# Retuned pacing of queued and background work in the two FFN stages, with context loads merged into fewer, reordered DMAs

A Trainium2 kernel in Tile, reviewed for correctness before it was run.

## The reference

~~~python
import math
import jax, jax.numpy as jnp
from jax import lax
import numpy as np
D_MODEL = 1024
BATCH = 1
SEQ = 1024
DEPTH = 1
GRID_W = 64
CTX_LEN = 256
N_HEADS_M = 4
D_MLSTM = 1024
HEAD_DIM_M = D_MLSTM // N_HEADS_M
MLSTM_CHUNK = 128
CONV_W = 3
N_GROUPS_S = 4
D_SGU = 1024
GROUP_DIM_S = D_SGU // N_GROUPS_S
SGU_CHUNK = 128
D_FF = 2816
N_MOD = 9
POS_BASE = 10000.0
F_BIAS_LO = 3.0
F_BIAS_HI = 6.0
EPS = 1e-6
PROJ_SIZES = (D_MLSTM, D_MLSTM, D_MLSTM, 4 * N_HEADS_M, D_MLSTM, D_SGU, D_SGU, D_MODEL, D_MODEL)
N_STATE_PIECES = 4
D_PROJ = sum(PROJ_SIZES)
kernel_name = 'hybrid_mlstm_sgu_macaron_block'
def rmsnorm(x, g):
    x32 = x.astype(jnp.float32)
    y = x32 * lax.rsqrt(jnp.mean(x32 * x32, axis=-1, keepdims=True) + EPS)
    return (y * g.astype(jnp.float32)).astype(x.dtype)
def modulate(x, shift, scale):
    return x * (1.0 + scale[:, None, :]) + shift[:, None, :]
def ffn_sublayer(h, shift, scale, gate, g, w_in, w_out):
    hn = modulate(rmsnorm(h, g), shift, scale)
    a, b = jnp.split(hn @ w_in, 2, axis=-1)
    y = (jax.nn.silu(a) * b) @ w_out
    return h + 0.5 * gate[:, None, :] * y
def grid_pos_emb(rows):
    t = jnp.arange(rows * GRID_W)
    r = (t // GRID_W).astype(jnp.float32)
    col = (t % GRID_W).astype(jnp.float32)
    quarter = D_MODEL // 4
    freqs = jnp.exp(-math.log(POS_BASE) * jnp.arange(quarter, dtype=jnp.float32) / quarter)
    ar = r[:, None] * freqs
    ac = col[:, None] * freqs
    return jnp.concatenate([jnp.sin(ar), jnp.cos(ar), jnp.sin(ac), jnp.cos(ac)], axis=-1)
def split_cols(p, sizes):
    out = []
    off = 0
    for s in sizes:
        out.append(p[..., off:off + s])
        off += s
    return out
def project(h, shift, scale, g, w_in, sizes):
    hn = modulate(rmsnorm(h, g), shift, scale)
    return split_cols(hn @ w_in[:, :sum(sizes)], sizes)
def short_conv(x, w, b):
    pad = CONV_W // 2
    s = x.shape[1]
    xp = jnp.pad(x, ((0, 0), (pad, pad), (0, 0)))
    return sum(xp[:, j:j + s] * w[j] for j in range(CONV_W)) + b
def to_heads(t):
    b, s, _ = t.shape
    return t.reshape(b, s, N_HEADS_M, HEAD_DIM_M).transpose(0, 2, 1, 3).astype(jnp.float32)
def mlstm_prep(q, k, v, gates, conv_w, conv_b, b_gates):
    qk = jax.nn.silu(short_conv(jnp.concatenate([q, k], axis=-1), conv_w, conv_b))
    q, k = jnp.split(qk, 2, axis=-1)
    q = to_heads(q) * HEAD_DIM_M ** -0.5
    k = to_heads(k)
    v = to_heads(v)
    gt = jnp.moveaxis((gates + b_gates).astype(jnp.float32), -1, 1)
    nh = N_HEADS_M
    fwd = (gt[:, :nh], jax.nn.log_sigmoid(gt[:, nh:2 * nh]))
    bwd = (gt[:, 2 * nh:3 * nh], jax.nn.log_sigmoid(gt[:, 3 * nh:]))
    return q, k, v, fwd, bwd
def zero_state(bsz):
    return (jnp.zeros((bsz, N_HEADS_M, HEAD_DIM_M, HEAD_DIM_M), jnp.float32),
            jnp.zeros((bsz, N_HEADS_M, HEAD_DIM_M), jnp.float32),
            jnp.zeros((bsz, N_HEADS_M), jnp.float32))
def mlstm_scan(q, k, v, li, lf, state, reverse, emit):
    if reverse:
        q, k, v = jnp.flip(q, 2), jnp.flip(k, 2), jnp.flip(v, 2)
        li, lf = jnp.flip(li, 2), jnp.flip(lf, 2)
    bsz, nh, s, dh = q.shape
    nc = s // MLSTM_CHUNK
    def to_chunks(t):
        return jnp.moveaxis(t.reshape(t.shape[:2] + (nc, MLSTM_CHUNK) + t.shape[3:]), 2, 0)
    tri = jnp.tril(jnp.ones((MLSTM_CHUNK, MLSTM_CHUNK), dtype=bool))
    def body(carry, xs):
        c_st, n_st, m_st = carry
        qc, kc, vc, lic, lfc = xs
        b = jnp.cumsum(lfc, axis=-1)
        g = b[..., -1]
        w = g[..., None] - b + lic
        m_new = jnp.maximum(g + m_st, jnp.max(w, axis=-1))
        ws = jnp.exp(w - m_new[..., None])
        decay = jnp.exp(g + m_st - m_new)
        c_new = decay[..., None, None] * c_st + jnp.einsum('bhsv,bhsk->bhvk', vc * ws[..., None], kc)
        n_new = decay[..., None] * n_st + jnp.einsum('bhs,bhsk->bhk', ws, kc)
        if not emit:
            return (c_new, n_new, m_new), None
        dm = b[..., :, None] - b[..., None, :] + lic[..., None, :]
        dm = jnp.where(tri, dm, -jnp.inf)
        a = b + m_st[..., None]
        m_t = jnp.maximum(a, jnp.max(dm, axis=-1))
        s_ts = jnp.einsum('bhtk,bhsk->bhts', qc, kc) * jnp.exp(dm - m_t[..., None])
        inter = jnp.exp(a - m_t)
        num = jnp.einsum('bhts,bhsv->bhtv', s_ts, vc) + inter[..., None] * jnp.einsum('bhvk,bhtk->bhtv', c_st, qc)
        den = jnp.sum(s_ts, axis=-1) + inter * jnp.einsum('bhk,bhtk->bht', n_st, qc)
        h = num / jnp.maximum(jnp.abs(den), jnp.exp(-m_t))[..., None]
        return (c_new, n_new, m_new), h
    state, hs = lax.scan(body, state, (to_chunks(q), to_chunks(k), to_chunks(v), to_chunks(li), to_chunks(lf)))
    if not emit:
        return None, state
    h = jnp.moveaxis(hs, 0, 2).reshape(bsz, nh, s, dh)
    if reverse:
        h = jnp.flip(h, 2)
    return h, state
def head_layernorm(h, g):
    mu = jnp.mean(h, axis=-1, keepdims=True)
    hc = h - mu
    y = hc * lax.rsqrt(jnp.mean(hc * hc, axis=-1, keepdims=True) + EPS)
    bsz, nh, s, dh = h.shape
    return y.transpose(0, 2, 1, 3).reshape(bsz, s, nh * dh) * g.astype(jnp.float32)
def spatial_gating(u, v, g, w_s, b_s):
    bsz, s, _ = v.shape
    nc = s // SGU_CHUNK
    vn = rmsnorm(v, g).reshape(bsz, nc, SGU_CHUNK, N_GROUPS_S, GROUP_DIM_S)
    mixed = jnp.einsum('gts,bnsgc->bntgc', w_s, vn) + jnp.swapaxes(b_s, 0, 1)[:, :, None]
    return u * mixed.reshape(bsz, s, D_SGU)
def merge_branches(pieces, h_m, g_head, g_sgu, w_s, b_s, w_a, w_b, w_o):
    o, u, vs, ga, gb = pieces
    y_a = jax.nn.sigmoid(o) * head_layernorm(h_m, g_head).astype(o.dtype)
    y_b = spatial_gating(jax.nn.gelu(u), jax.nn.gelu(vs), g_sgu, w_s, b_s)
    mixed = jax.nn.sigmoid(ga) * (y_a @ w_a) + jax.nn.sigmoid(gb) * (y_b @ w_b)
    return mixed @ w_o
def setup_inputs(seed: int = 0) -> dict:
    key = jax.random.key(seed)
    ks = jax.random.split(key, 28)
    f32 = jnp.float32
    L = DEPTH
    def nrm(k, shape, s):
        return jax.random.normal(k, shape, f32) * s
    def gain(k, shape):
        return 1.0 + 0.05 * jax.random.normal(k, shape, f32)
    i_bias = nrm(ks[10], (L, 2, N_HEADS_M), 0.1)
    f_bias = jnp.linspace(F_BIAS_LO, F_BIAS_HI, N_HEADS_M, dtype=f32) + nrm(ks[11], (L, 2, N_HEADS_M), 0.1)
    return {
        'x': nrm(ks[0], (BATCH, SEQ, D_MODEL), 1.0),
        'c': nrm(ks[1], (BATCH, D_MODEL), 1.0),
        'ctx': nrm(ks[2], (BATCH, CTX_LEN, D_MODEL), 1.0),
        'c_ctx': nrm(ks[3], (D_MODEL,), 1.0),
        'w_ada': nrm(ks[4], (L, D_MODEL, N_MOD * D_MODEL), 0.5 * D_MODEL ** -0.5),
        'b_ada': nrm(ks[5], (L, N_MOD * D_MODEL), 0.01),
        'g_ffn1': gain(ks[6], (L, D_MODEL)),
        'w_ffn1_in': nrm(ks[7], (L, D_MODEL, 2 * D_FF), D_MODEL ** -0.5),
        'w_ffn1_out': nrm(ks[8], (L, D_FF, D_MODEL), D_FF ** -0.5),
        'g_mix': gain(ks[9], (L, D_MODEL)),
        'w_in': nrm(ks[12], (L, D_MODEL, D_PROJ), D_MODEL ** -0.5),
        'b_gates': jnp.stack([i_bias, f_bias], axis=2).reshape(L, 4 * N_HEADS_M),
        'conv_qk_w': nrm(ks[13], (L, CONV_W, 2 * D_MLSTM), CONV_W ** -0.5),
        'conv_qk_b': nrm(ks[14], (L, 2 * D_MLSTM), 0.01),
        'g_head': gain(ks[15], (L, D_MLSTM)),
        'g_sgu': gain(ks[16], (L, D_SGU)),
        'w_s': nrm(ks[17], (L, N_GROUPS_S, SGU_CHUNK, SGU_CHUNK), SGU_CHUNK ** -0.5),
        'b_s': 1.0 + nrm(ks[18], (L, N_GROUPS_S, SGU_CHUNK), 0.1),
        'w_branch_a': nrm(ks[19], (L, D_MLSTM, D_MODEL), D_MLSTM ** -0.5),
        'w_branch_b': nrm(ks[20], (L, D_SGU, D_MODEL), D_SGU ** -0.5),
        'w_out': nrm(ks[21], (L, D_MODEL, D_MODEL), D_MODEL ** -0.5),
        'g_ffn2': gain(ks[22], (L, D_MODEL)),
        'w_ffn2_in': nrm(ks[23], (L, D_MODEL, 2 * D_FF), D_MODEL ** -0.5),
        'w_ffn2_out': nrm(ks[24], (L, D_FF, D_MODEL), D_FF ** -0.5),
        'g_final': gain(ks[25], (D_MODEL,)),
    }
def reference(x, c, ctx, c_ctx, w_ada, b_ada, g_ffn1, w_ffn1_in, w_ffn1_out, g_mix, w_in, b_gates,
              conv_qk_w, conv_qk_b, g_head, g_sgu, w_s, b_s, w_branch_a, w_branch_b, w_out,
              g_ffn2, w_ffn2_in, w_ffn2_out, g_final):
    rows = x.shape[1] // GRID_W
    bsz = x.shape[0]
    h = x + grid_pos_emb(rows).astype(x.dtype)[None]
    hc = ctx
    for layer in range(DEPTH):
        is_last = layer == DEPTH - 1
        mods = jnp.split(jax.nn.silu(c) @ w_ada[layer] + b_ada[layer], N_MOD, axis=-1)
        mods_c = jnp.split(jax.nn.silu(c_ctx)[None] @ w_ada[layer] + b_ada[layer], N_MOD, axis=-1)
        h = ffn_sublayer(h, mods[0], mods[1], mods[2], g_ffn1[layer], w_ffn1_in[layer], w_ffn1_out[layer])
        hc = ffn_sublayer(hc, mods_c[0], mods_c[1], mods_c[2], g_ffn1[layer], w_ffn1_in[layer], w_ffn1_out[layer])
        p_lat = project(h, mods[3], mods[4], g_mix[layer], w_in[layer], PROJ_SIZES)
        ctx_sizes = PROJ_SIZES[:N_STATE_PIECES] if is_last else PROJ_SIZES
        p_ctx = project(hc, mods_c[3], mods_c[4], g_mix[layer], w_in[layer], ctx_sizes)
        q_l, k_l, v_l, gf_l, gb_l = mlstm_prep(*p_lat[:N_STATE_PIECES], conv_qk_w[layer], conv_qk_b[layer], b_gates[layer])
        q_c, k_c, v_c, gf_c, gb_c = mlstm_prep(*p_ctx[:N_STATE_PIECES], conv_qk_w[layer], conv_qk_b[layer], b_gates[layer])
        state0 = zero_state(bsz)
        hcf, st_f = mlstm_scan(q_c, k_c, v_c, gf_c[0], gf_c[1], state0, False, not is_last)
        hcb, st_b = mlstm_scan(q_c, k_c, v_c, gb_c[0], gb_c[1], state0, True, not is_last)
        hlf, _ = mlstm_scan(q_l, k_l, v_l, gf_l[0], gf_l[1], st_f, False, True)
        hlb, _ = mlstm_scan(q_l, k_l, v_l, gb_l[0], gb_l[1], st_b, True, True)
        y_lat = merge_branches(p_lat[N_STATE_PIECES:], hlf + hlb, g_head[layer], g_sgu[layer], w_s[layer], b_s[layer],
                               w_branch_a[layer], w_branch_b[layer], w_out[layer])
        h = h + mods[5][:, None, :] * y_lat
        if not is_last:
            y_ctx = merge_branches(p_ctx[N_STATE_PIECES:], hcf + hcb, g_head[layer], g_sgu[layer], w_s[layer], b_s[layer],
                                   w_branch_a[layer], w_branch_b[layer], w_out[layer])
            hc = hc + mods_c[5][:, None, :] * y_ctx
            hc = ffn_sublayer(hc, mods_c[6], mods_c[7], mods_c[8], g_ffn2[layer], w_ffn2_in[layer], w_ffn2_out[layer])
        h = ffn_sublayer(h, mods[6], mods[7], mods[8], g_ffn2[layer], w_ffn2_in[layer], w_ffn2_out[layer])
    return rmsnorm(h, g_final)
_drawn_inputs = setup_inputs
def setup_inputs(seed=0):
    import zlib
    import numpy as np
    out = dict(_drawn_inputs(seed))
    spreads = {}
    factors = {'ctx': 8.0,
     'c_ctx': 6.7,
     'b_ada': 7.727,
     'g_ffn1': 8.0,
     'g_mix': 5.962,
     'conv_qk_w': 63.08,
     'conv_qk_b': 64.0,
     'g_head': 64.0,
     'g_sgu': 8.0,
     'b_s': 6.049,
     'g_ffn2': 8.0}
    for name, (base, spread) in spreads.items():
        noise = np.random.default_rng([zlib.crc32(name.encode()), seed]).standard_normal(out[name].shape)
        drawn = base * np.exp(spread * noise) if base else spread * noise
        out[name] = __import__('jax').numpy.asarray(drawn.astype(out[name].dtype))
    for name, factor in factors.items():
        out[name] = (out[name] * factor).astype(out[name].dtype)
    return out
~~~

## The kernel before

This version passed the check below.

Parts that the change does not touch are left out, as marked.

~~~python
from collections import deque
from contextlib import ExitStack
import numpy as np
import concourse.bass as bass
import concourse.tile as tile
from concourse import mybir
F32 = mybir.dt.float32
F32R = mybir.dt.float32r
I32 = mybir.dt.int32
AF = mybir.ActivationFunctionType
ALU = mybir.AluOpType
PSUM = bass.MemoryType.PSUM
DRAM = bass.MemoryType.DRAM
D = 1024
SEQ = 1024
CTX = 256
DFF = 2816
NH = 4
HD = 256
NKT = D // 128
NF = DFF // 128
EPS = 1e-6
BIG = 1e30
NFP = NF // 2
VEC = {}
# ... lines 26 to 32 left out
NVEC = _o
COST = lambda f: getattr(f, 'cost', 512)
MODG = lambda d: d % 2 == 0
PSEQ = (1, 7, 2, 4, 5, 6, 3)
RSEQ = (1, 2, 7, 4, 6, 5, 3)
# ... lines 38 to 42 left out
def _build(ctx, tc, nc, a, out):
    V, S, G, T = nc.vector, nc.scalar, nc.gpsimd, nc.tensor
    def pool(name, **kw):
        return ctx.enter_context(tc.tile_pool(name=name, bufs=1, reuse_waits="tile", **kw))
# ... lines 47 to 51 left out
    hsp = dr.tile([2, NKT, 128, 512], F32, name="hsp")
    ybsp, yasp, osp, gasp, gbsp, mbsp = (dr.tile([2, NKT, 128, 512], F32, name=n)
                                         for n in ("ybsp", "yasp", "osp", "gasp", "gbsp", "mbsp"))
    ksp, qsp, vsp, vnsp = (dr.tile([8, 128, 1024], F32, name=n) for n in ("ksp", "qsp", "vsp", "vnsp"))
    kcsp = dr.tile([8, 128, 256], F32, name="kcsp")
    vcsp = dr.tile([2, 128, 1024], F32, name="vcsp")
    scr = dr.tile([2, 64, 2, 128], F32, name="scr")
    srow = dr.tile([2, NH, 2, 8, 128], F32, name="srow")
    vec = cp.tile([128, NVEC], F32, name="vec")
    nc.sync.dma_start(vec, a["vec"])
    cst = cp.tile([128, 5, 128], F32, name="cst")
# ... lines 63 to 65 left out
    ones = cp.tile([128, 128], F32, name="ones")
    G.memset(ones, 1.0)
    epst = cp.tile([128, 1], F32, name="epst")
# ... lines 69 to 75 left out
    def t2(name, dt=F32, shape=(128, 512)):
        return tp.tile(list(shape), dt, name=name, tag="t2", bufs=12)
    def mm_ps(name):
        return ps.tile([128, 512], F32, name=name, tag="mm", bufs=4)
    def sm_ps(name):
        return ps.tile([128, 512], F32, name=name, tag="sm", bufs=4)
    class Weights:
        def __init__(self, order, name):
            self.c = ExitStack()
            self.pool = self.c.enter_context(tc.tile_pool(name=name, bufs=1, reuse_waits="tile"))
# ... lines 86 to 89 left out
        def load(self):
            n, i, w = self.order.popleft()
            src = a[n][i]
            if self.n % 4 < 2:
                raw = self.pool.tile([128, w], F32, name="raw", tag="raw", bufs=2)
            else:
                raw = hnp.tile([128, w], F32, name="raw", tag="pg1", bufs=8)
            self.n += 1
            nc.sync.dma_start(raw, src)
            hl = self.pool.tile([128, 2, w], F32R, name="hl", tag="hl", bufs=3)
            split(hl, raw)
            self.ready.append((n, i, hl))
            self.held += 1
        def take(self, n, i):
            if not self.ready:
                self.load()
            n_, i_, hl = self.ready.popleft()
            assert (n, i) == (n_, i_)
            return hl
        def done(self, n=1):
            self.held -= n
            while self.order and self.held < 3:
                self.load()
    def split(hl, src):
        S.copy(hl[:, 0, :], src)
        V.tensor_sub(hl[:, 1, :], src, hl[:, 0, :].bitcast(F32))
    todo = deque()
    def nop():
        pass
    credit = [0]
    def pump(w):
        credit[0] = min(credit[0] + w, 512) if todo else 0
        while todo and credit[0] >= 512:
            f = todo.popleft()
            credit[0] -= COST(f)
            f()
    def flush():
        while todo:
            todo.popleft()()
    def mm3(pt, terms, first=True):
        n = len(terms) * 3
        i = 0
        for lh, ll, rh, rl in terms:
            for x, y in ((lh, rh), (lh, rl), (ll, rh)):
                T.matmul(pt, x, y, start=first and i == 0, stop=i == n - 1, skip_group_check=True)
# ... lines 135 to 140 left out
    def hnpage(tb, name):
        return hnp.tile([128, 2, 512], F32R, name=name, tag=f"pg{tb}", bufs=8)
    class Norm:
# ... lines 144 to 146 left out
        def sq(self, d, first=None):
            nt = self.nt
            if d == 0 if first is None else first:
                self.acc = t2("acc")
                S.activation(self.acc[:, :nt], self.h[d], AF.Square)
# ... lines 152 to 155 left out
        def sums(self, nj):
# ... lines 157 to 159 left out
            return p4
        def rstd(self):
            nj = self.nt // 128
            p4 = self.sums(nj)
            y = rsqrt(p4[:, :nj], nj, 1.0 / D, self.act)
            self.diag = t2("diag")
            for j in range(nj):
                V.tensor_scalar(self.diag[:, j * 128:(j + 1) * 128], ident, y[:, j:j + 1], None, ALU.mult)
        def bcast(self):
            rb = sm_ps("rb")
            T.matmul(rb[:, :self.nt], ones, self.diag[:, :self.nt], start=True, stop=True)
            self.rb = rb[:, :self.nt]
        def stat(self):
            for d in range(NKT):
                self.sq(d)
            self.rstd()
            self.bcast()
        def mod(self, d, sc, sh, hi, lo):
            t = t2("nt")[:, :self.nt]
# ... lines 179 to 183 left out
            else:
                S.activation(hi, t, AF.Identity, bias=sh[:, d:d + 1])
                V.scalar_tensor_tensor(lo, t, sh[:, d:d + 1], hi.bitcast(F32), ALU.add, ALU.subtract)
        def queue(self, sc, sh, pages, off=0, gap=(6, 4, 0), cost=512):
            todo.extend([nop] * gap[0] + [self.rstd] + [nop] * gap[1] + [self.bcast] + [nop] * gap[2])
            for d in range(NKT):
                def f(d=d):
                    pg = pages[d]
                    self.mod(d, sc, sh, pg[:, 0, off:off + self.nt], pg[:, 1, off:off + self.nt])
                f.cost = cost
                todo.append(f)
        def inplace(self, d, sc, sh):
            t = self.h[d]
            V.scalar_tensor_tensor(t, t, sc[:, d:d + 1], self.rb, ALU.mult, ALU.mult)
# ... lines 198 to 214 left out
    class Factors:
# ... lines 216 to 218 left out
        def put(self, alloc, p, k, src):
            pg = alloc(p)
            split(pg, src)
            self.pages.setdefault(p, {})[k] = pg
        def ready(self, p):
            return len(self.pages.get(p, ())) == 4
        def early(self, alloc, p, k):
            self.put(alloc, p, k, self.lo[k if p == 1 else k + 4])
        def late(self, alloc, half, pairs=False):
            x1, x2, y1, y2 = self.lo[:4], self.lo[4:], self.hi[:4], self.hi[4:]
            def sub(eng, dst, a_, b_):
# ... lines 230 to 247 left out
    SEQ = (1, 6, 5, 7, 2, 4, 3)
    HSEQ = (1, 2, 5, 6, 7, 4, 3)
    class Gate:
        def __init__(self, name, raw, ring, depth, sums, pairs, head):
            self.name, self.raw, self.ring, self.depth, self.sums, self.pairs = name, raw, ring, depth, sums, pairs
            fs = [f for kp in range(pairs) for f in (kp, kp + pairs)]
            self.head = fs[:head]
            self.steps = [(f, p) for p in HSEQ for f in self.head] + [(f, p) for f in fs[head:] for p in SEQ]
# ... lines 256 to 276 left out
        def load(self):
# ... lines 278 to 293 left out
            split(hl, src)
            self.ready.append((key, hl))
            self.held += 1
            if p == 3:
                del self.s[f]
        def prod(self, pt, f, p, pages, first):
# ... lines 300 to 302 left out
            for k in range(4):
                sl = slice(k * 128, (k + 1) * 128)
                for x, y in ((0, 0), (0, 1), (1, 0)):
                    T.matmul(pt, hl[:, x, sl], pages[p][k][:, y, :], start=first and i == 0, stop=i == 11,
                             skip_group_check=not first)
                    i += 1
                pump(512)
# ... lines 310 to 342 left out
        def out(self, f, lo, hi, store):
            kp = f % self.pairs
            if f < self.pairs:
                self.g[kp] = lo, hi
                store(1, kp, lo)
                return
            lo1, hi1 = self.g.pop(kp)
            mid = self.mid()
            def sub(d, x, y):
                return lambda: V.tensor_tensor(d, x, y, ALU.subtract)
            def st(p, t):
                return lambda: store(p, kp, t)
            for fn in (st(2, lo), sub(lo1, hi1, lo1), sub(hi1, hi, hi1), st(7, hi1), sub(mid, hi, lo1), st(3, hi),
                       st(5, lo1), sub(lo, lo, mid), st(4, lo), st(6, mid)):
                fn.cost = 1152
                todo.append(fn)
    OSEQ = (1, 2, 4, 7, 6, 5, 3)
    class Out:
        def __init__(self, name, raw, fsp, hlsp, graw, wring, gring, depth):
            self.name, self.raw, self.fsp, self.hlsp = name, raw, fsp, hlsp
            self.graw, self.wring, self.gring, self.depth = graw, wring, gring, depth
            self.order = deque((p, kp) for p in OSEQ for kp in range(NFP))
            self.rw = {}
            self.ready = deque()
# ... lines 367 to 369 left out
        def page(self, f):
            if f not in self.rw:
                self.rw[f] = self.raw(f)
                nc.sync.dma_start(self.rw[f], a[self.name][f])
            return self.rw[f][:, 0:512], self.rw[f][:, 512:1024]
        def load(self):
            p, kp = self.order.popleft()
            if p in self.hlsp:
                g = self.gring()
                nc.sync.dma_start(g.bitcast(F32), self.hlsp[p][kp])
            else:
                g = self.graw()
                nc.sync.dma_start(g, self.fsp[p][kp])
            if p in (1, 2):
                src = self.page(kp if p == 1 else kp + NFP)[0]
            else:
                a11, a21 = self.page(kp)
                a12, a22 = self.page(kp + NFP)
                if p == 7:
                    V.tensor_tensor(a21, a11, a21, ALU.subtract)
# ... lines 390 to 396 left out
            if p == 4:
                V.tensor_tensor(a22, a22, a21, ALU.add)
            if p not in self.hlsp:
                gr, g = g, self.gring()
                split(g, gr)
            self.ready.append((p, kp, w, g))
        def run(self, post, post3, last, tick, halves=1):
            for p in OSEQ:
                grp = p not in (2, 3)
                adbank[0] = mm_ps if p == 6 else sm_ps
                if grp:
                    pts = [(sm_ps if p in (4, 6) else mm_ps)("po") for _ in range(4)]
                def tile_(pt, kp, m, w, g, cs=slice(0, 512)):
                    sl = slice(m * 128, (m + 1) * 128)
                    for i, (x, y) in enumerate(((0, 0), (0, 1), (1, 0))):
                        T.matmul(pt[:, cs], w[:, x, sl], g[:, y, cs], start=grp and kp == 0 and i == 0,
                                 stop=kp == NFP - 1 and i == 2, skip_group_check=not grp)
                    pump(512 // halves)
                group = self.depth if p == 3 else 0
                for kp in range(NFP - group):
                    p_, kp_, w, g = self.ready.popleft()
                    assert (p, kp) == (p_, kp_)
                    for m, pt in enumerate(pts):
                        tile_(pt, kp, m, w, g)
                    self.fill()
                    if tick is not None and p not in (4, 7):
                        tick()
                for hx in range(halves if p == 3 else 0):
                    cs = slice(hx * 512 // halves, (hx + 1) * 512 // halves)
                    for m, pt in enumerate(pts):
                        for p_, kp_, w, g in list(self.ready)[:group]:
                            assert p_ == p
                            tile_(pt, kp_, m, w, g, cs)
                        post3(m, pt, hx, cs)
                if p != 3:
                    post(p, pts)
            last()
    HLP = (3, 5, 6)
    HEAD = 3
    warm = cp.tile([128, 1], F32, name="warm")
    fx = pool("fx", side="right")
    def fxpage(name, dt=F32R, shape=(128, 2, 512)):
        return fx.tile(list(shape), dt, name=name, tag="fx", bufs=12)
    def fpage(p):
        if p in (1, 2):
            return hnpage(0, "fa")
        return hnpage(1, "fb") if p in (5, 6) else fxpage("fc")
    xps = []
    def xpage(tag, name, shape=(128, 1024), dt=F32):
        if not xps:
            xps.append(pool("x"))
        return xps[0].tile(list(shape), dt, name=name, tag=tag, bufs=4)
    def rawpg(name="rawq"):
# ... lines 450 to 452 left out
    class Stage:
        def __init__(self, nm, w_in, ring2):
            self.nm, self.ring2, self.rg, self.n = nm, ring2, None, 0
            self.c, self.ch = ExitStack(), ExitStack()
            hp = self.ch.enter_context(tc.tile_pool(name="h" + nm, bufs=1, side="right", reuse_waits="tile"))
            self.h = [[hp.tile([128, 512], F32, name="h", tag="h", bufs=16) for _ in range(NKT)] for _ in range(2)]
# ... lines 459 to 461 left out
        def head(self):
            s1s = [fxpage("s1s", F32) for _ in range(2)]
            s1v = deque(pg[:, i, :] for pg in s1s for i in range(2))
            self.q = Gate(self.w_in, lambda f: fxpage("rawh", F32, (128, 1024)), self.ring, 4,
                          lambda n: s1v.popleft(), NFP, HEAD)
# ... lines 467 to 473 left out
        def rpage(self, name, shape=(128, 2, 512), dt=F32R):
            return self.rg.tile(list(shape), dt, name=name, tag="ring2", bufs=self.ring2)
        def ring(self):
            i = self.n
            self.n += 1
            if self.rg is None or i % (4 + self.ring2) < 4:
                return xpage("ring", "ring", (128, 2, 512), F32R)
            return self.rpage("ring")
        def store(self, p, kp, t):
            if p in HLP:
                pg = self.rg.tile([128, 2, 512], F32R, name="fhl", tag="sums_h", bufs=2)
                split(pg, t)
                nc.sync.dma_start(self.hlsp[p][kp], pg.bitcast(F32))
            else:
                nc.sync.dma_start(self.fsp[p][kp], t)
        def gate(self, items, tick=None):
            self.fsp = {p: dr.tile([NFP, 128, 512], F32, name=f"fsp{self.nm}{p}") for p in SEQ if p not in HLP}
            self.hlsp = {p: dr.tile([NFP, 128, 2, 512], F32, name=f"fsp{self.nm}{p}") for p in HLP}
            q, F = self.q, self.F
            q.raw = lambda f: xpage("raw", "rawq")
            q.fill()
            todo.extend(items)
            for n, (f, p) in enumerate(q.steps):
                while not F.ready(p):
                    todo.popleft()()
                if p == 3 and self.rg is None:
                    self.ch.close()
                    self.rg = self.c.enter_context(tc.tile_pool(name="rg" + self.nm, bufs=1, side="right", reuse_waits="tile"))
                    self.n = 0
                    q.depth = 4 + self.ring2
                    q.sums = lambda n: self.rg.tile([128, 512], F32, name=n, tag="sums", bufs=2)
                    q.mid = lambda: self.rg.tile([128, 512], F32, name="ft", tag="ft", bufs=1)
                q.step(f, p, F.pages, self.store)
                if tick is not None and n % 4 == 0 and n > 36:
                    tick()
            flush()
        def rawpage(self, f):
            if f < 4 or 12 <= f < 16:
                return hnp.tile([128, 1024], F32, name="rw", tag="pg0", bufs=8)
            if f < 12:
                return hnp.tile([128, 1024], F32, name="rw", tag="pg1", bufs=8)
            return fxpage("rw", F32, (128, 1024))
        def outp(self, name, graw, gring, gate, nlo, lo_rows, final, keep, tick=None, halves=1, first=None):
            o = Out(name, self.rawpage, self.fsp, self.hlsp, graw,
                    lambda: xpage("ring", "wring", (128, 2, 512), F32R), gring, 4)
            o.fill()
            h3 = [self.rg.tile([128, 1024], F32, name="h3", tag="sums_h", bufs=2) if d % 4 == 0 else
                  fxpage("h3", F32, (128, 1024)) for d in range(NKT)]
            hv = [[h3[d][:, tb * 512:(tb + 1) * 512] for d in range(NKT)] for tb in range(2)]
# ... lines 523 to 525 left out
            X, Y = [None] * 4, [None] * 4
            def acc(tb, d, src, sq=None):
                V.scalar_tensor_tensor(hv[tb][d], src, gate[:, d:d + 1], hv[tb][d], ALU.mult, ALU.add)
                if sq is not None:
                    nj[tb].sq(d, sq)
                    keep(tb, d, hv[tb][d])
            def later(fs, cost):
                for f in fs:
                    f.cost = cost
                    todo.append(f)
            def post(p, pts):
                ms = list(enumerate(pts))
                if p == 1:
                    for m, pt in ms:
# ... lines 540 to 564 left out
                elif p == 5:
                    flush()
                    for m, pt in ms:
                        V.tensor_add(Y[m], Y[m], pt)
                    todo.extend([nop, nj[0].rstd])
                    for m in range(4):
                        later([lambda m=m: acc(1, m + 4, Y[m], m == 0)], 2048 // halves)
                    todo.append(lambda: nlo(nj[0]))
                    later([lambda d=d: lo_rows(nj[0], d) for d in range(NKT)], 1536 // halves)
            nh = []
            def post3(m, pt, hx, cs):
# ... lines 576 to 580 left out
                if m == 0:
                    nh.append(Tail([h_[:, cs] for h_ in hv[1]], nj[1].acc[:, cs], 512 // halves))
                    first(nh[-1])
                n_ = nh[-1]
                V.scalar_tensor_tensor(n_.h[m], pt[:, cs], gate[:, m:m + 1], n_.h[m], ALU.mult, ALU.add)
                n_.sq(m, m == 3)
                if m == 3:
                    final(n_, cs)
            o.run(post, post3, (lambda: final(nj[1])) if halves == 1 else nop, tick, halves)
    def rsqrt(src, n, scale, act=False):
        x = cp.tile([128, 8], F32, name="rs_x", tag="rs_x", bufs=2)[:, :n]
        y = cp.tile([128, 8], F32, name="rs_y", tag="rs_y", bufs=2)[:, :n]
        z = cp.tile([128, 8], F32, name="rs_z", tag="rs_z", bufs=2)[:, :n]
# ... lines 594 to 604 left out
    sc2 = cp.tile([128, 2, 8], F32, name="sc2")
    S.activation(sc2[:, 0, :], vs_("c"), AF.Silu)
    S.activation(sc2[:, 1, :], vs_("c_ctx"), AF.Silu)
    mods = cp.tile([128, 9, 2, 8], F32, name="mods")
    cp.tile([128, 32], F32, name="pad")
# ... lines 610 to 614 left out
    def ada_acc(eng, acc, pgt, q, k, first):
        if eng is G:
            G.tensor_scalar(acc if first else pgt, pgt, sc2[:, q, k:k + 1], 0.0, ALU.mult, ALU.add)
            if not first:
                G.tensor_tensor(acc, acc, pgt, ALU.add)
        elif first:
# ... lines 621 to 636 left out
    def ada_steps(page, accp, m, conds):
        reds = [cp.tile([128, 32], F32, name="adred", tag="adred", bufs=4) for _ in conds]
        for hf in range(2):
            accs = [accp.tile([128, 512], F32, name="adacc", tag=f"adacc{i}", bufs=1) for i in range(len(conds))]
# ... lines 641 to 659 left out
    NQ = 4
    QW = 1024 // NQ
    QD = QW // 128
    KP = 512 // QW
    def ada_pages(qt):
        pages = []
        for kp in range(NKT // KP):
            pg = hnp.tile([128, KP, 2, QW], F32, name="adapg", tag=f"pg{1 - qt // 2}", bufs=8)
            for i in range(KP):
                src = a["w_ada"][kp * KP + i].rearrange("p (m c) -> p m c", m=9)[:, 0:2, qt * QW:(qt + 1) * QW]
                nc.sync.dma_start(pg[:, i], src)
            pages.append(pg)
        return pages
    def ada_mm(pages):
# ... lines 674 to 677 left out
        return pr
    def ada_out(qt, pr):
        row = t2("adrow", shape=(2, 2 * QW))
        S.copy(row, pr[0:2, 0:2 * QW])
        pc = sm_ps("adc")
        for i in range(2 * QD):
            T.matmul(pc[:, 2 * i:2 * i + 2], row[:, i * 128:(i + 1) * 128], ident[0:2, 0:2], start=True, stop=True)
        sl = slice(qt * QD, (qt + 1) * QD)
        bv = vs_("b_ada").rearrange("p (m d) -> p m d", m=9)
        for q in range(2):
            V.tensor_add(mods[:, 0:2, q, sl],
                         pc[:, 0:4 * QD].rearrange("p (m d q) -> p m d q", m=2, q=2)[:, :, :, q], bv[:, 0:2, sl])
            scale_mod(0, 1, q, "g_ffn1", sl)
    smod = cp.tile([128, 3, 2, 8], F32, name="smod")
    def scale_mod(i, m, q, g, sl=slice(0, 8)):
        V.scalar_tensor_tensor(smod[:, i, q, sl], mods[:, m, q, sl], 1.0, vs_(g)[:, sl], ALU.add, ALU.mult)
    hgate = cp.tile([128, 2, 2, 8], F32, name="hgate")
    def half_gate(i, m, q):
        V.tensor_scalar(hgate[:, i, q, :], mods[:, m, q, :], 0.5, None, ALU.mult)
    def it(f, *args):
        return lambda: f(*args)
    gcsp = dr.tile([NFP, 2, 128, 2, 256], F32, name="gcsp")
    W = Weights([("w1i", f, 1024) for f in range(2 * NF)], "w1")
    A = Stage("1", "w1i", 3)
    h = A.h
    hcp = [fxpage("hc", F32, (128, 4, 256)) for _ in range(2)]
    hc = [hcp[d // 4][:, d % 4, :] for d in range(NKT)]
    pos = fxpage("pos", F32, (128, 320))
    def load_c(hc):
        for d in range(NKT):
            nc.sync.dma_start(hc[d], a["cT"][d])
    def add_pos(tb, d):
        hv = h[tb][d].rearrange("p (r c) -> p r c", c=64)
        if d < 4:
            pv = pos[:, d * 16 + tb * 8:d * 16 + tb * 8 + 8].unsqueeze(2).to_broadcast([128, 8, 64])
        else:
            o = 64 + (d - 4) * 64
            pv = pos[:, o:o + 64].unsqueeze(1).to_broadcast([128, 8, 64])
        V.tensor_tensor(hv, hv, pv, ALU.add)
    junk = sm_ps("junk")
    for _ in range(10):
        T.matmul(junk[:, 0:128], ones, ones, start=True, stop=True)
    apg = [ada_pages(0)]
    load_c(hc)
    for qt in (1, 2, 3):
        apg.append(ada_pages(qt))
    nc.sync.dma_start(cst[:, 1:], a["cst"].rearrange("p (a b) -> p a b", a=5)[:, 1:])
    nc.sync.dma_start(pos, a["pos"])
    hncp = [fxpage("hnc", F32R, (128, 2, 2, 256)) for _ in range(4)]
    hnc = [hncp[d // 2][:, d % 2] for d in range(NKT)]
    nct = Norm(hc, 256, V)
    def mod0(d):
        nct.mod(d, smod[:, 0, 1, :], mods[:, 0, 1, :], hnc[d][:, 0, :], hnc[d][:, 1, :])
    prs = [ada_mm(apg[0])]
    for d in range(NKT):
        nct.sq(d)
    prs.append(ada_mm(apg[1]))
    nct.rstd()
    for qt in range(NQ):
        ada_out(qt, prs[qt])
        if qt < 2:
            prs.append(ada_mm(apg[qt + 2]))
        if qt == 0:
            nct.bcast()
        if qt:
            W.load()
        for d in range(qt * QD, (qt + 1) * QD):
            mod0(d)
    n1 = [Norm(h[tb], 512, V) for tb in range(2)]
    s0, b0 = smod[:, 0, 0, :], mods[:, 0, 0, :]
    def slow(fn, *args, cost=1024):
        f = it(fn, *args)
        f.cost = cost
        todo.append(f)
    for f in range(NF):
        if f < NKT:
            for tb in range(2):
                nc.sync.dma_start(h[tb][f], a["xT"][f, :, tb * 512:(tb + 1) * 512])
        if 2 <= f < 2 + NKT:
            for tb in range(2):
                slow(add_pos, tb, f - 2)
                slow(n1[tb].sq, f - 2)
                slow(nc.sync.dma_start, hsp[tb, f - 2], h[tb][f - 2], cost=0)
        if f == 2 + NKT:
            todo.extend([n1[0].rstd, nop, n1[1].rstd, nop, n1[0].bcast, n1[1].bcast])
            for d in range(NKT):
                slow(n1[0].inplace, d, s0, b0)
                slow(A.F.early, fpage, 1 if d < 4 else 2, d % 4)
            for d in range(NKT):
                slow(n1[1].inplace, d, s0, b0)
        if f == 12:
            A.head()
# ... lines 770 to 790 left out
    def adapg1():
        return A.rg.tile([128, 512], F32, name="adapg", tag="adapg", bufs=2)
    class Rg:
        def tile(self, *args, **kw):
            return A.rg.tile(*args, **kw)
# ... lines 796 to 803 left out
    bg = background()
    def tick():
        next(bg, None)
    A.gate(A.F.late(fpage, lambda k: []), tick)
    s1_, b1_ = smod[:, 1, 0, :], mods[:, 3, 0, :]
    FM = Factors(None, None)
    wready, raws = deque(), deque()
    def wload(f):
# ... lines 812 to 815 left out
        else:
            pg = rawpg("rawc")
            nc.sync.dma_start(pg, a["w1o"][f])
            raw = [pg[:, i * 512:(i + 1) * 512] for i in range(2)]
        raws.append(raw)
    crn = [0]
    def cring():
        crn[0] += 1
        return A.rpage("wring") if (crn[0] - 1) % 7 < 3 else ringpg("wring")
    def wsplit(f):
        g = A.rg.tile([128, 2, 256], F32R, name="gc", tag=("sums", "adapg")[f % 2], bufs=2)
# ... lines 827 to 829 left out
        for i in range(2):
            hl.append(cring())
            split(hl[-1], raw[i])
        wready.append((hl, g))
    def low(n_, d):
        FM.lo = n_.h
        if d in (3, 4):
            wload(d - 3)
        elif d == 5:
            wsplit(0)
        n_.inplace(d, s1_, b1_)
        FM.early(fpage, 1 if d < 4 else 2, d % 4)
    def fin1(n_):
        FM.hi = n_.h
        todo.extend([nop, n_.rstd, nop, nop, nop, n_.bcast])
        for fn in FM.late(fpage, lambda k: [it(n_.inplace, k, s1_, b1_)], True):
            slow(fn, cost=832)
    A.outp("w1o", lambda: A.rpage("graw", (128, 512), F32), lambda: xpage("raw", "gring", (128, 2, 512), F32R),
           hgate[:, 0, 0, :], lambda n_: n_.bcast(), low, fin1,
           lambda tb, d, t: nc.sync.dma_start(hsp[tb, d], t), tick)
    for _ in bg:
        pass
    hcp = [t2("hc", F32, (128, 2, 256)) for _ in range(4)]
    hc = [hcp[d // 2][:, d % 2, :] for d in range(NKT)]
    load_c(hc)
    pcs = [mm_ps("pc") for _ in range(4)]
    wload(2)
    wsplit(1)
    for f in range(NF):
        hl, g = wready.popleft()
        for d in range(NKT):
            sl = slice((d % 4) * 128, (d % 4 + 1) * 128)
            pt = pcs[d // 2][:, (d % 2) * 256:(d % 2 + 1) * 256]
            for i, (x, y) in enumerate(((0, 0), (0, 1), (1, 0))):
                T.matmul(pt, hl[d // 4][:, x, sl], g[:, y, :], start=f == 0 and d % 2 == 0 and i == 0,
                         stop=f == NF - 1 and i == 2, skip_group_check=True)
            pump(256)
        if f + 3 < NF:
            wload(f + 3)
        if f + 2 < NF:
            wsplit(f + 2)
    flush()
    A.c.close()
    nct = Norm(hc, 256, V)
    nct.act = True
    for d in range(NKT):
        V.scalar_tensor_tensor(hc[d], pcs[d // 2][:, (d % 2) * 256:(d % 2 + 1) * 256], hgate[:, 0, 1, d:d + 1], hc[d],
                               ALU.mult, ALU.add)
        nct.sq(d)
    flexes = []
    def flex(name):
# ... lines 881 to 883 left out
        flexes.append((es, es.enter_context(tc.tile_pool(name=name, bufs=1, side="right", reuse_waits="tile"))))
    def fl(tag, name, shape, dt, bufs):
        return flexes[-1][1].tile(list(shape), dt, name=name, tag=tag, bufs=bufs)
# ... lines 887 to 890 left out
    class Stream:
# ... lines 892 to 899 left out
        def fill(self):
            while self.q and len(self.ready) < 4 + self.extra:
                if isinstance(self.q[0], Bar):
                    if not self.q[0].up:
                        return
                    self.q.popleft()
# ... lines 906 to 909 left out
                split(hl, src)
                self.ready.append((run, hl))
        def run(self, n, hook=None):
            for i in range(n):
                if not self.ready:
                    self.fill()
                run, hl = self.ready.popleft()
                run(hl)
                self.fill()
                if hook is not None:
                    hook(i)
        def part(self, n, extra, hook=None):
# ... lines 922 to 926 left out
    def fpages(p):
        while not FM.ready(p):
            todo.popleft()()
        return FM.pages[p]
    THREE = ((0, 0), (0, 1), (1, 0))
    class Rows:
# ... lines 933 to 941 left out
        def load(self, p, k):
            if p in (1, 2):
                i = k if p == 1 else k + 4
                if i not in self.r:
                    self.get(i, rawpg if p == 1 else raw2)
                return self.r[i][:, 0:512]
# ... lines 948 to 958 left out
        def prod(self, p, k, hl):
# ... lines 960 to 962 left out
            if p == 7 and k == 0:
                self.B = self.pt
            pg = fpages(p)[k]
            for m in range(4):
                sl = slice(m * 128, (m + 1) * 128)
                for i, (x, y) in enumerate(THREE):
                    T.matmul(self.pt[m], pg[:, x, sl], hl[:, y, :], start=first and k == 0 and i == 0,
                             stop=k == 3 and i == 2, skip_group_check=not first)
                pump(512)
            if k == 3:
# ... lines 973 to 1063 left out
    def rows_steps(name, emit, side=(), early=False):
# ... lines 1065 to 1076 left out
        return n, r.bar
    def pair_steps(*args):
        pr = Pair(*args)
        for p in pr.steps:
# ... lines 1081 to 1162 left out
    GN = gpg[:, 0:160].rearrange("p (i c) -> p i c", i=10)
# ... lines 1164 to 1192 left out
    COL = colpg[:, 0:384].rearrange("p (a b) -> p a b", a=3)
    decB = colpg[:, 384:512]
    def gate_math():
# ... lines 1196 to 1220 left out
        R = t2("R", shape=(128, 2, 128))
        V.tensor_copy(R, rp[:, 0:256].rearrange("p (a b) -> p a b", a=2))
        Q = raw2("Q")[:, 0:640].rearrange("p (a b) -> p a b", a=5)
# ... lines 1224 to 1234 left out
        GR = t2("GR", shape=(1, 256))
# ... lines 1236 to 1283 left out
        CB = t2("CB", shape=(128, 320))
# ... lines 1285 to 1300 left out
        RB = t2("RB", shape=(64, 2, 128))
# ... lines 1302 to 1316 left out
    csp = dr.tile([NH, 2, 128, 514], F32, name="csp")
# ... lines 1318 to 1338 left out
    def contexts():
        kv = ctx_load(0)
        yield
        for h_ in range(NH):
            kc, vc_ = kv
            C = [fl("C", "C", (128, 2, 257), F32, 2) for _ in range(2)]
# ... lines 1345 to 1480 left out
    BOTH = (0, 1)
    AHEAD = [(0, 0, BOTH), (1, 0, BOTH), (0, 1, BOTH), (1, 1, BOTH)] + [(dt, kh, BOTH) for dt in range(2, NKT) for kh in range(2)]
# ... lines 1483 to 1488 left out
    class Head:
# ... lines 1490 to 1549 left out
        def loop(self, hook):
# ... lines 1551 to 1554 left out
            for t in range(8):
                for d in range(2):
# ... lines 1557 to 1572 left out
                    hmv = hm[hf][:, nn, :]
                    if n not in done:
                        S.activation(hmv, pn[:, 0:256], AF.Copy, scale=dn)
                        done.add(n)
# ... lines 1577 to 1625 left out
    FILL = ((4, 6), (0, 2, 4, 6, 7), (0, 2, 4, 6), (0, 1, 2))
    for h_ in range(NH):
        hd = heads[h_]
        def hook(t):
# ... lines 1630 to 1635 left out
            if h_ + 1 < NH:
                if t == 1:
                    heads.append(Head(h_ + 1))
                    heads[-1].kq()
                    heads[-1].begin()
# ... lines 1641 to 1661 left out
    B = Stage("2", "w2i", 5)
# ... lines 1663 to 1670 left out
    for tb in range(2):
        for d in range(NKT):
            nc.sync.dma_start(h2[tb][d], hsp[tb, d])
    m7, m6 = smod[:, 2, 0, :], mods[:, 6, 0, :]
    B.head()
    n3 = [Norm(h2[tb], 512, V) for tb in range(2)]
# ... lines 1677 to 1683 left out
        V.scalar_tensor_tensor(hv, pt, mods[:, 5, 0, dt:dt + 1], hv, ALU.mult, ALU.add)
        n3[tb].sq(dt)
        nc.sync.dma_start(hsp[tb, dt], hv)
    for tb in range(2):
        tiles("w_o", [(dt, kh, (tb,)) for dt in range(NKT) for kh in range(2)], mixp, fin_o)
    for tb in range(2):
        st.run(2 * NKT)
        if tb == 0:
            todo.extend([nop] * 4 + [n3[0].rstd] + [nop] * 4 + [n3[0].bcast])
            for p in (1, 2):
                for k in range(4):
                    todo.append(lambda k=k, p=p: n3[0].inplace(k if p == 1 else k + 4, m7, m6))
                    todo.append(lambda k=k, p=p: B.F.early(fpage, p, k))
    flush()
    n1_ = n3[1]
    B.gate([n1_.rstd] + [nop] * 3 + [n1_.bcast] + B.F.late(fpage, lambda k: [lambda: n1_.inplace(k, m7, m6)]))
    def put(n_, tb, d, pool_, cs=slice(0, 512)):
        o_ = n_.h[d]
        if pool_:
            G.tensor_tensor(o_, o_, n_.rs, ALU.mult)
        else:
            V.scalar_tensor_tensor(o_, o_, vc("g_final", d), n_.rb, ALU.mult, ALU.mult)
        nc.sync.dma_start(out[d, :, tb * 512 + cs.start:tb * 512 + cs.stop], o_)
    def bc(n_):
        n_.bcast()
        n_.rs = t2("rbs")[:, :n_.nt]
        S.copy(n_.rs, n_.rb)
    def fin2(n_, cs):
        n_.rstd()
        bc(n_)
        for d in (5, 4, 6, 0, 7, 1, 2, 3):
# ... lines 1715 to 1718 left out
    B.outp("w2o", lambda: xpage("raw", "graw", (128, 512)), lambda: B.rpage("gring"), hgate[:, 1, 0, :],
           lambda n_: n_.bcast(), lambda n_, d: put(n_, 0, d, False), fin2, lambda tb, d, t: None, halves=2, first=scaled)
def _tiles(w):
    k, n = w.shape
# ... lines 1723 to 1725 left out
def layout(x, c, ctx, c_ctx, w_ada, b_ada, g_ffn1, w_ffn1_in, w_ffn1_out, g_mix, w_in, b_gates,
# ... lines 1727 to 1739 left out
    r["xT"] = np.ascontiguousarray(x.T).reshape(8, 128, 1024)
    r["cT"] = np.ascontiguousarray(ctx.T).reshape(8, 128, 256)
    parts = {
        "b_ada": _cols(A(b_ada)[0]), "g_ffn1": _cols(A(g_ffn1)[0]), "g_mix": _cols(A(g_mix)[0]),
# ... lines 1744 to 1784 left out
def kernel(**inputs):
# ... lines 1786 to 1788 left out
    nc = bacc.Bacc("TRN2", target_bir_lowering=False, num_devices=1)
    arrays, args = {}, {}
    for name, v in arrs.items():
        arrays[f"in_{name}_dram"] = v
        args[name] = nc.dram_tensor(f"in_{name}_dram", v.shape, mybir.dt.from_np(v.dtype), kind="ExternalInput").ap()
    out = nc.dram_tensor("out_0_dram", (8, 128, 1024), F32, kind="ExternalOutput").ap()
    with tile.TileContext(nc) as tc:
        build(tc, args, out)
    r = run_bass_kernel_spmd(nc, [arrays], core_ids=[0])
    got = np.asarray(r.results[0]["out_0_dram"]).reshape(D, SEQ)
    return np.ascontiguousarray(got.T).reshape(1, SEQ, D)
~~~

## The change

The helpers `it` and `slow` move to the top so that `gate` can queue its factor-page work at a cost of 640 per item, spreading it more thinly between matmuls. The background modulation work starts slightly later in stage 1's gate but ticks every third step, and it leaves the shared PSUM banks alone near the end of product 2 of the output. `load_c` fills each multi-row context page with one DMA, and its first call is issued after the second group of ada pages. Stage 2 gets two more idle queue entries between `rstd` and `bcast`.

~~~diff
--- before.py
+++ after.py
@@ -115,8 +115,14 @@
         V.tensor_sub(hl[:, 1, :], src, hl[:, 0, :].bitcast(F32))
     todo = deque()
     def nop():
         pass
+    def it(f, *args):
+        return lambda: f(*args)
+    def slow(fn, *args, cost=1024):
+        f = it(fn, *args)
+        f.cost = cost
+        todo.append(f)
     credit = [0]
     def pump(w):
         credit[0] = min(credit[0] + w, 512) if todo else 0
         while todo and credit[0] >= 512:
@@ -418,9 +424,9 @@
                     assert (p, kp) == (p_, kp_)
                     for m, pt in enumerate(pts):
                         tile_(pt, kp, m, w, g)
                     self.fill()
-                    if tick is not None and p not in (4, 7):
+                    if tick is not None and p not in (4, 7) and not (p == 2 and kp > 6):
                         tick()
                 for hx in range(halves if p == 3 else 0):
                     cs = slice(hx * 512 // halves, (hx + 1) * 512 // halves)
                     for m, pt in enumerate(pts):
@@ -491,9 +497,10 @@
             self.hlsp = {p: dr.tile([NFP, 128, 2, 512], F32, name=f"fsp{self.nm}{p}") for p in HLP}
             q, F = self.q, self.F
             q.raw = lambda f: xpage("raw", "rawq")
             q.fill()
-            todo.extend(items)
+            for fn in items:
+                slow(fn, cost=640)
             for n, (f, p) in enumerate(q.steps):
                 while not F.ready(p):
                     todo.popleft()()
                 if p == 3 and self.rg is None:
@@ -503,9 +510,9 @@
                     q.depth = 4 + self.ring2
                     q.sums = lambda n: self.rg.tile([128, 512], F32, name=n, tag="sums", bufs=2)
                     q.mid = lambda: self.rg.tile([128, 512], F32, name="ft", tag="ft", bufs=1)
                 q.step(f, p, F.pages, self.store)
-                if tick is not None and n % 4 == 0 and n > 36:
+                if tick is not None and n % 3 == 0 and n > 42:
                     tick()
             flush()
         def rawpage(self, f):
             if f < 4 or 12 <= f < 16:
@@ -693,20 +700,18 @@
         V.scalar_tensor_tensor(smod[:, i, q, sl], mods[:, m, q, sl], 1.0, vs_(g)[:, sl], ALU.add, ALU.mult)
     hgate = cp.tile([128, 2, 2, 8], F32, name="hgate")
     def half_gate(i, m, q):
         V.tensor_scalar(hgate[:, i, q, :], mods[:, m, q, :], 0.5, None, ALU.mult)
-    def it(f, *args):
-        return lambda: f(*args)
     gcsp = dr.tile([NFP, 2, 128, 2, 256], F32, name="gcsp")
     W = Weights([("w1i", f, 1024) for f in range(2 * NF)], "w1")
     A = Stage("1", "w1i", 3)
     h = A.h
     hcp = [fxpage("hc", F32, (128, 4, 256)) for _ in range(2)]
     hc = [hcp[d // 4][:, d % 4, :] for d in range(NKT)]
     pos = fxpage("pos", F32, (128, 320))
-    def load_c(hc):
-        for d in range(NKT):
-            nc.sync.dma_start(hc[d], a["cT"][d])
+    def load_c(hcp, n):
+        for i, pg in enumerate(hcp):
+            nc.sync.dma_start(pg, a["cT"][i * n:(i + 1) * n].rearrange("d p t -> p d t"))
     def add_pos(tb, d):
         hv = h[tb][d].rearrange("p (r c) -> p r c", c=64)
         if d < 4:
             pv = pos[:, d * 16 + tb * 8:d * 16 + tb * 8 + 8].unsqueeze(2).to_broadcast([128, 8, 64])
@@ -717,11 +722,11 @@
     junk = sm_ps("junk")
     for _ in range(10):
         T.matmul(junk[:, 0:128], ones, ones, start=True, stop=True)
     apg = [ada_pages(0)]
-    load_c(hc)
-    for qt in (1, 2, 3):
-        apg.append(ada_pages(qt))
+    apg.append(ada_pages(1))
+    load_c(hcp, 4)
+    apg += [ada_pages(2), ada_pages(3)]
     nc.sync.dma_start(cst[:, 1:], a["cst"].rearrange("p (a b) -> p a b", a=5)[:, 1:])
     nc.sync.dma_start(pos, a["pos"])
     hncp = [fxpage("hnc", F32R, (128, 2, 2, 256)) for _ in range(4)]
     hnc = [hncp[d // 2][:, d % 2] for d in range(NKT)]
@@ -744,12 +749,8 @@
         for d in range(qt * QD, (qt + 1) * QD):
             mod0(d)
     n1 = [Norm(h[tb], 512, V) for tb in range(2)]
     s0, b0 = smod[:, 0, 0, :], mods[:, 0, 0, :]
-    def slow(fn, *args, cost=1024):
-        f = it(fn, *args)
-        f.cost = cost
-        todo.append(f)
     for f in range(NF):
         if f < NKT:
             for tb in range(2):
                 nc.sync.dma_start(h[tb][f], a["xT"][f, :, tb * 512:(tb + 1) * 512])
@@ -850,9 +851,9 @@
     for _ in bg:
         pass
     hcp = [t2("hc", F32, (128, 2, 256)) for _ in range(4)]
     hc = [hcp[d // 2][:, d % 2, :] for d in range(NKT)]
-    load_c(hc)
+    load_c(hcp, 2)
     pcs = [mm_ps("pc") for _ in range(4)]
     wload(2)
     wsplit(1)
     for f in range(NF):
@@ -1695,9 +1696,9 @@
                     todo.append(lambda k=k, p=p: n3[0].inplace(k if p == 1 else k + 4, m7, m6))
                     todo.append(lambda k=k, p=p: B.F.early(fpage, p, k))
     flush()
     n1_ = n3[1]
-    B.gate([n1_.rstd] + [nop] * 3 + [n1_.bcast] + B.F.late(fpage, lambda k: [lambda: n1_.inplace(k, m7, m6)]))
+    B.gate([n1_.rstd] + [nop] * 5 + [n1_.bcast] + B.F.late(fpage, lambda k: [lambda: n1_.inplace(k, m7, m6)]))
     def put(n_, tb, d, pool_, cs=slice(0, 512)):
         o_ = n_.h[d]
         if pool_:
             G.tensor_tensor(o_, o_, n_.rs, ALU.mult)
~~~

## The check

The check is the build for the chip, then a run in the instruction-level simulator with its race detector on. The run must end, and the outputs must be finite and agree with the reference within bounds. The ways it can end:

A. it passes
B. a data race: two accesses to the same memory (SBUF, PSUM or DRAM) that nothing orders, a PSUM bank conflict among them
C. a semaphore race: a wait that different increments can meet, or an increment or clear that is not ordered with a wait and can change what the wait sees
D. deadlock or hang: instructions wait on each other for ever, whether the build finds the cycle, the simulator stops, or the run times out
E. NaN or inf turns up in an output or on the way
F. wrong values: finite, but they differ from the reference by more than the check allows
G. a read of memory that was never written or still holds another tile's data, or an access out of bounds
H. the build refuses the kernel: no space, an operand or instruction that the hardware rules do not allow, or a check of the builder such as low-precision accumulation
I. the chip stops the program with an error

## The review, before the run

**Helper move.** `it` and `slow` are closures of `_build`. They need only `todo`, which exists just above them, and `gate` runs later still. `it(f, *args)` binds its argument, so the loop `for fn in items: slow(fn, cost=640)` has no late-binding fault. `fin1` already wraps `late` items in the same way.

**Queue order and readiness.** `todo` stays FIFO; only pacing changes. One pop takes credit from 512 to -128, so about 0.8 items run per `pump(512)`. A page that is late is still forced by `while not F.ready(p): todo.popleft()()` before `q.step`. No product can read an unwritten factor page.

**Closing the h pool.** `self.ch.close()` runs at the first p == 3. `HSEQ` puts 3 last, with three heads per product, so this is step 18. Products 1, 2, 5, 6, 7, 4 and 3 have all passed the ready test by then. Every visible use of the h rows by a `late` item feeds such a page, so the slower pace should leave no read of `h` behind the close. The body of `late` is not fully shown. As a cross-check, steps 0 to 17 give 72 pumps, or about 57 items.

**fx slots.** Six raw pages, two `s1s` pages and twelve factor pages share 12 buffers, and a slot is taken at first write. The danger would be factor pages overtaking the `s1s` writes. The new cost moves puts later, which is the safe direction. The last raw pages free as the `p == 3` loads run, and a ring of 4 lets the load for step 18 proceed once step 14 is done. No cycle appears.

**Background ticks.** `A.rg` is created at step 18 and the first tick now comes at n = 45, so it is never None. The gate has 22 × 7 = 154 steps. Ticks there go from 29 (40..152 by 4) to 37 (45..153 by 3).

In `Out.run`, product 1 adds 11. Product 2 now adds 7 instead of 11, because kp 7..10 are skipped. Cumulative ticks, old against new, are 40/48 after product 1, 51/55 after product 2, 62/66 after product 6 and 73/77 after product 5. At every output-stage reader of `hgate`, `smod` or `mods`, at least as many background steps are traced as before. `next(bg, None)` and `for _ in bg: pass` cover early and late ends.

**PSUM for background work.** `adbank[0]` selects the tag that the current product does not own, and products 4 and 7 remain excluded. The skip removes possible `sm` use just before product 4 takes four `sm` tiles. In the gate the tick strides 4 and 3 are both coprime to 7, so neither relied on one phase of the product cycle. The hidden part of `ada_steps` deserves the least trust: a PSUM tile held across a yield could now meet a different boundary. Its evacuation would still not depend on product 4, so it could be scheduled early.

**Context loads.** `a["cT"][i * n:(i + 1) * n].rearrange("d p t -> p d t")` gives [128, 4, 256] for two pages and [128, 2, 256] for four. Both match the tiles and cover all eight rows. `hc[d]` remains a view of page d // n, row d % n. The partition is dim 0 on the SBUF side and the last dim is contiguous, as the Trainium skill's DMA page asks. Both visible callers pass the new arguments.

**Startup order.** Ada pages 0 and 1 take the eight `pg1` slots and pages 2 and 3 take the eight `pg0` slots. Moving the cT load between them creates no slot wait.

**Stage 2 nops.** `rstd`, five nops and `bcast` use about nine pumps and finish around step 2. Page 5 is needed at step 6. The `sm` tile for `rb` is written before the `inplace` reads in the same FIFO.

**Numerics.** The expressions and dtypes in the changed lines are unchanged.

Chances: A 0.90, B 0.01, C 0.01, D 0.03, E 0.01, F 0.01, G 0.01, H 0.02, I 0.00

Forecast: A

## The result

The version passed the check.

## An earlier try

An earlier version of this change deadlocked:

~~~text
DeadlockException: Deadlock detected!
Tile rw_5276 (needed by I-5277, InstDMACopy from kernel.py::382) is waiting for a slot of tag 'pg0' of pool 'hn' (bufs=8); all of that tag's slots are held by fa_1221, fa_1255, fa_1302, fa_1336, fa_1372, fa_1406, fa_1453, fa_1487.
Tile rw_5340 (needed by I-5341, InstDMACopy from kernel.py::382) is waiting for a slot of tag 'pg1' of pool 'hn' (bufs=8); all of that tag's slots are held by fb_2014, fb_2036, fb_2058, fb_2080, fb_2101, fb_2122, fb_2143, fb_2165.
Tile fc_2341 (needed by I-2342, InstTensorCopy from kernel.py::114) is waiting for a slot of tag 'fx' of pool 'fx' (bufs=12); all of that tag's slots are held by fc_2188, fc_2208, fc_2228, fc_2250, fc_2271, fc_2294, fc_2308, fc_2312, fc_2318, fc_2327, rawh_1515, rawh_1733.
Tile y2_2522 (needed by I-2523, InstTensorTensor from kernel.py::337) is waiting for a slot of tag 't2' of pool 't2' (bufs=12); all of that tag's slots are held by p1_2067, p1_2089, u1_2237, u1_2259, u1_2470, u1_2497, x1_2110, x1_2131, x1_2153, x1_2175, y2_2281, y2_2304.
[cut]
~~~

From that version to this one:

~~~diff
--- before.py
+++ after.py
@@ -246,28 +246,25 @@
             if pairs:
                 for k in (1, 2, 3, 0):
                     res += [sub(V, x2[k], x2[k], x1[k]), put(4, k, x2[k]), put(3, k, y2[k])]
                 return res
             for k in range(4):
                 res += [sub(V, x2[k], x2[k], x1[k]), put(4, k, x2[k])]
             res += [put(3, k, y2[k]) for k in range(4)]
             return res
     SEQ = (1, 6, 5, 7, 2, 4, 3)
-    HSEQ = (5, 6, 7, 4, 3)
+    HSEQ = (1, 2, 5, 6, 7, 4, 3)
     class Gate:
         def __init__(self, name, raw, ring, depth, sums, pairs, head):
             self.name, self.raw, self.ring, self.depth, self.sums, self.pairs = name, raw, ring, depth, sums, pairs
             fs = [f for kp in range(pairs) for f in (kp, kp + pairs)]
             self.head = fs[:head]
-            self.steps = [(f, p) for p in (1, 2) for f in self.head]
-            for o in range(0, head, 2):
-                self.steps += [(f, p) for p in HSEQ for f in self.head[o:o + 2]]
-            self.steps += [(f, p) for f in fs[head:] for p in SEQ]
+            self.steps = [(f, p) for p in HSEQ for f in self.head] + [(f, p) for f in fs[head:] for p in SEQ]
             self.order = deque(self.steps)
             self.ready = deque()
             self.held = 0
             self.s = {}
             self.u = {}
             self.g = {}
         def fill(self):
             while self.order and self.held < self.depth:
                 self.load()
@@ -435,19 +432,19 @@
                     for m, pt in enumerate(pts):
                         for p_, kp_, w, g in list(self.ready)[:group]:
                             assert p_ == p
                             tile_(pt, kp_, m, w, g, cs)
                         post3(m, pt, hx, cs)
                 if p != 3:
                     post(p, pts)
             last()
     HLP = (3, 5, 6)
-    HEAD = 4
+    HEAD = 3
     warm = cp.tile([128, 1], F32, name="warm")
     fx = pool("fx", side="right")
     def fxpage(name, dt=F32R, shape=(128, 2, 512)):
         return fx.tile(list(shape), dt, name=name, tag="fx", bufs=12)
     def fpage(p):
         if p in (1, 2):
             return hnpage(0, "fa")
         return hnpage(1, "fb") if p in (5, 6) else fxpage("fc")
     xps = []
@@ -467,19 +464,19 @@
             self.h = [[hp.tile([128, 512], F32, name="h", tag="h", bufs=16) for _ in range(NKT)] for _ in range(2)]
             self.F = Factors(*self.h)
             self.w_in = w_in
             self.q = None
         def head(self):
             s1s = [fxpage("s1s", F32) for _ in range(2)]
             s1v = deque(pg[:, i, :] for pg in s1s for i in range(2))
             self.q = Gate(self.w_in, lambda f: fxpage("rawh", F32, (128, 1024)), self.ring, 4,
                           lambda n: s1v.popleft(), NFP, HEAD)
-            self.heads = [(f, i) for i in (0, 1) for f in self.q.head[:3]]
+            self.heads = [(f, i) for i in (0, 1) for f in self.q.head]
         def preload(self):
             if self.heads:
                 f, i = self.heads.pop(0)
                 self.q.half(f, i)
                 if i:
                     self.q.presum(f)
         def rpage(self, name, shape=(128, 2, 512), dt=F32R):
             return self.rg.tile(list(shape), dt, name=name, tag="ring2", bufs=self.ring2)
         def ring(self):
@@ -508,19 +505,19 @@
                     todo.popleft()()
                 if p == 3 and self.rg is None:
                     self.ch.close()
                     self.rg = self.c.enter_context(tc.tile_pool(name="rg" + self.nm, bufs=1, side="right", reuse_waits="tile"))
                     self.n = 0
                     q.depth = 4 + self.ring2
                     q.sums = lambda n: self.rg.tile([128, 512], F32, name=n, tag="sums", bufs=2)
                     q.mid = lambda: self.rg.tile([128, 512], F32, name="ft", tag="ft", bufs=1)
                 q.step(f, p, F.pages, self.store)
-                if tick is not None and n % 4 == 0 and n > 36:
+                if tick is not None and n % 3 == 0 and n > 42:
                     tick()
             flush()
         def rawpage(self, f):
             if f < 4 or 12 <= f < 16:
                 return hnp.tile([128, 1024], F32, name="rw", tag="pg0", bufs=8)
             if f < 12:
                 return hnp.tile([128, 1024], F32, name="rw", tag="pg1", bufs=8)
             return fxpage("rw", F32, (128, 1024))
         def outp(self, name, graw, gring, gate, nlo, lo_rows, final, keep, tick=None, halves=1, first=None):
~~~

## Which parts matter

Each of these was run through the same check:

- the change without its part at lines 422 to 495 (from `if tick is not None and p not in (4, 7):`) of the kernel before: passed the check

## Why

**fx slots, the risky place.** `fpage` sends products 7, 4 and 3 to `fxpage("fc")`, four pages each. Those twelve pages equal the tag's `bufs=12`, and they stay in use until the gate's last steps. Every `rawh` page must therefore leave before the last product-3 page is first written. As far as the visible lines show, at least one of a head's raw pages is kept until its p == 3 load has run, after which the code does `del self.s[f]`.

In this version the heads walk `HSEQ = (1, 2, 5, 6, 7, 4, 3)` together: steps 12–14 are product 7, steps 15–17 product 4, and steps 18–20 product 3. These loads read weights, not factor pages. With depth 4 and a ring of four, the loads of steps 18, 19 and 20 reuse the ring slots of steps 14, 15 and 16. Those steps need only products 7 and 4. At that point 8 fc pages and 3 raw pages fill 11 of 12 slots. The loads then run and the raw pages leave, so product 3's pages fit. The two `s1s` pages must be free by then; their last reader is in lines left out, and the passing runs answer for them.

**What broke the earlier try.** It had `HEAD = 4`. Products 1 and 2 ran for all heads, then products 5, 6, 7, 4, 3 ran for one pair of heads before the other. The first product 3 is step 16, and the second pair's p == 3 loads are steps 26 and 27.

- In code order, product 3's pages come first, forced by `while not F.ready(p)` before step 16. The second pair's p == 3 loads come later.
- On this reading the later of these held what the earlier one needed. `fc_2341` waited while ten fc pages and two `rawh` pages held the tag: 10 + 2 = 12. The message does not say which heads the two belong to. `self.q.head[:3]` preloads one head of the second pair, and even one such page leaves 11 slots for twelve fc pages.
- In the visible `late`, the four `put(3, k, y2[k])` come last. With ten fc pages held, `fc_2341` is thus the third page of product 3.
- The second pair's products were stuck too. `y2_2522` waited on `t2`, which was full of `p1`, `x1`, `u1` and `y2` partials. That the first pair held its share until its own product 3 is a reading, because the code that makes these tiles is left out.
- The `rw` waits on `pg0` and `pg1` come from `Out.page`, after the gate, and their holders `fa` and `fb` are read throughout the gate. They look like consequences.

The fix also restored the count of heads and changed the tick line. The line `n % 4 == 0 and n > 36` had passed in the kernel before, and the message names fx slots, so the schedule is the likely cause. Neither edit was run alone (not run).

**Closing the h pool.** Both gates use `late` without `pairs`, so its last four items are the product-3 puts. `ready(3)` needs all four. When `self.ch.close()` is reached, every `late` item has been issued, at any pace. Pacing such as `cost=640` cannot leave one behind.

**Pacing and the skipped ticks.** The change without lines 422 to 495, that is, without `not (p == 2 and kp > 6)` and without `slow(fn, cost=640)`, passed too. So the check passes without the pair of them; neither was removed alone (not run).

**Ticks.** The first tick is at n = 45, well after step 18 sets `A.rg`. A tick at a step before 18 could use `A.rg` while it is still None (not run). Ticks number 37 in the gate against 29 before, and product 2 then skips four, so the output stage never lags the old version.

**Context loads.** `rearrange("d p t -> p d t")` gives [128, 4, 256] for two pages and [128, 2, 256] for four, matching the tiles and covering rows 0 to 7. A wrong `n` would not match the tile's shape (not run).

**Not settled.** The bodies of `background` and `Gate.step` and most of `ada_steps` are left out, so the PSUM lifetimes there rest on the passing runs.

## On a chip

The pass shows neither the speed these pacing edits aim at nor the gain from fewer context DMAs; nothing shown times either. The Trainium skill's PSUM page says the chip does not arbitrate colliding bank accesses but raises an error, so the absence of collisions on a chip rests on the ordering the simulator checked.

## The review in hindsight

The forecast was right. The deciding step was the fx count together with "`HSEQ` puts 3 last, with three heads per product, so this is step 18". The deadlocked try gave that property up across its heads: its second pair came after the first pair's product 3.

Two steps were weaker than they looked. The review wrote "One pop takes credit from 512 to -128, so about 0.8 items run per `pump(512)`". It overlooked the cap in `min(credit[0] + w, 512)`. After a pop the credit goes -128, 384, then 512 instead of 896, so one item runs every two pumps. Its 57 items by step 17 should be about 36, before forced pops, and the stage 2 prologue takes about 13 pumps, not nine. The conclusions survive because `while not F.ready(p)` forces late pages.

On fx it named factor pages overtaking `s1s` as the danger and followed only the load of step 18. The three raw pages left by then must all leave, so steps 19 and 20 needed the same check. The h-pool argument can now be closed: the diff of the earlier try shows the end of `late`, which was left out of the code the review had, and there the product-3 puts are the last items.

## What to carry to other kernels

When one tag's pages fill all its slots by the end of a phase, list every other tile in that tag and find the step that lets each go. In code order, that release must not depend on work that needs the last page. Regrouping steps can break this even when each step is unchanged, as the earlier try suggests. When a pacing rule caps its credit, step it through a few trips by hand instead of dividing rates.
